# A change to a kernel

A Trainium2 kernel in raw Bass. Each change is traced through the code before it is run; then its result is given, and at the end why.

## The inputs

From the reference program:

~~~python
D_MODEL = 1024
BATCH = 1
SEQ = 512
DEPTH = 1
HEAD_DIM = 64
NSA_HEADS = 8
NSA_KV_HEADS = 2
SWA_HEADS = 8
SWA_KV_HEADS = 2
CMP_BLOCK = 32
CMP_STRIDE = 16
CMP_HIDDEN = 256
SLC_BLOCK = 64
N_SELECT = 16
NSA_WINDOW = 512
SWA_WINDOW = 128
Q_BLOCK = 128
RMS_EPS = 1e-6
NEG = -1e30
BIG = 1e30
NSA_WIDTH = NSA_HEADS * HEAD_DIM
SWA_WIDTH = SWA_HEADS * HEAD_DIM
KV_NSA = NSA_KV_HEADS * HEAD_DIM
KV_SWA = SWA_KV_HEADS * HEAD_DIM
SPLIT_SIZES = (NSA_WIDTH, 2 * KV_NSA, 2 * KV_NSA, 2 * KV_NSA, 3 * NSA_HEADS, NSA_WIDTH,
               SWA_WIDTH, 2 * KV_SWA, SWA_WIDTH, 2 * D_MODEL)
D_IN = sum(SPLIT_SIZES)
DEPTH_2 = 2
N_MIXERS = 2
N_A = (DEPTH_2 + 1) // 2
N_B = DEPTH_2 // 2
N_META = 16
EXPAND = 2
E_CONV = EXPAND * D_MODEL
CONV_WIDTH = 3
E_MLSTM = EXPAND * D_MODEL
N_HEADS = 4
DV = E_MLSTM // N_HEADS
DK = DV // 2
QK = N_HEADS * DK
CHUNK = 64
_drawn_inputs = setup_inputs
def setup_inputs(seed=0):
    out = dict(first_inputs(seed))
    for name, value in second_inputs(seed + 1).items():
        if name != "x":
            out[name + "_2"] = value
    return out
def setup_inputs(seed=0):
    import zlib
    import numpy as np
    out = dict(_drawn_inputs(seed))
    spreads = {}
    factors = {'b_ada': 2.928, 'pe_cmp_k': 45.209, 'pe_cmp_v': 8.0, 'mlstm_head_norm_w_2': 4.69}
    for name, (base, spread) in spreads.items():
        noise = np.random.default_rng([zlib.crc32(name.encode()), seed]).standard_normal(out[name].shape)
        drawn = base * np.exp(spread * noise) if base else spread * noise
        out[name] = __import__('jax').numpy.asarray(drawn.astype(out[name].dtype))
    for name, factor in factors.items():
        out[name] = (out[name] * factor).astype(out[name].dtype)
    return out
~~~

## The kernel

This version passes the check below. Parts that the changes do not touch are left out, as marked.

~~~python
import numpy as np
import concourse.bass as bass
from concourse import mybir
from concourse.alu_op_type import AluOpType as ALU
from contextlib import ExitStack, contextmanager
F32 = mybir.dt.float32
F32R = mybir.dt.float32r
ACT = mybir.ActivationFunctionType
AX = mybir.AxisListType
P = 128
D = 1024
KD = D // P
T1 = 512
META = 16
T2 = META + T1
EPS = 1e-6
NEG = -1e30
DH = 64
NH = 8
QT = T1 // P
NPAIR = NH // 2
CB, CS = 32, 16
NC = (T1 - CB) // CS + 1
WINDOW = 128
LH = 4
# ... lines 26 to 28 left out
TB1 = [(0, 0, T1)]
TB2 = [(0, 0, META + 256), (1, META + 256, 256)]
STILES = [(0, META)] + [(META + P * j, P) for j in range(T1 // P)]
N_ADA = 8
N_PROJ, N_CMP, N_ATT, N_WO, N_OUT = 8, 4, 16, 4, 4
N_CIN, N_COUT, N_MLSTM = 32, 8, 40
STAGES = dict(proj=N_PROJ, cmp=N_CMP, att=N_ATT, wo=N_WO, out=N_OUT,
              cin=N_CIN, cout=N_COUT, mlstm=N_MLSTM)
START = {}
for _name, _n in STAGES.items():
    START[_name] = sum(v for k, v in list(STAGES.items())[:len(START)])
N_CHUNKS = sum(STAGES.values())
SMALL = [("c", KD), ("b_ada", 24), ("g_pre", KD), ("g_post", KD), ("w_gate", 24 * KD), ("sinks", NH),
         ("w_k2", 2 * P), ("w_v2", 2 * DH), ("norm_w", 3 * KD), ("conv_w", 3 * KE), ("head_w", KE),
         ("mgate_b", 1), ("pe", 2 * CB)]
class Counter:
    def __init__(self, name, sem, known):
        self.name, self.sem, self.known, self.n = name, sem, known, 0
        self.loop, self.outer, self.loops = None, 0, {}
    def enter(self, loop):
        self.loop, self.outer, self.n = loop, self.n, 0
# ... lines 50 to 52 left out
        self.loop = None
class Engine:
    def __init__(self, eng, counters, known, points):
        self.e, self.counters, self.known, self.points = eng, counters, known, points
        self.own = counters[0]
        self.loop = None
# ... lines 59 to 63 left out
        self.loop = name
        with self.e.bass.Fori(0, count, 1, engines=[self.e.engine]) as i:
# ... lines 66 to 69 left out
        self.loop, self.i = None, 0
    def done(self, ins, point=None, counter=None):
        c = counter or self.own
        ins.then_inc(c.sem, 1)
        c.n += 1
        if point:
            self.points[point] = (c.name, c.loop, c.n)
        return ins
    def value(self, name, loop, local, lag=0):
        if loop is None:
            return local
        first, per, trips = self.known["loops"][name, loop]
# ... lines 82 to 85 left out
    def wait(self, point, lag=0):
        if point in self.known["points"]:
            name, loop, local = self.known["points"][point]
            self.e.wait_ge(self.known["sems"][name], self.value(name, loop, local, lag))
        else:
            assert not self.known["points"], point
    def after_own(self):
        if self.known["points"]:
            self.e.wait_ge(self.own.sem, self.value(self.own.name, self.loop, self.own.n))
def build(nc, known, wstream, w_ada, smalls, x_t, meta_t, w_mgate, out_t):
    points, ctx = {}, ExitStack()
    with ctx:
        def sb(name, shape, dt=F32, stack=ctx, side="left"):
            return stack.enter_context(nc.sbuf_tensor(name, [P] + list(shape), dt, side=side))
        def psum(name, shape):
            return ctx.enter_context(nc.psum_tensor(name, [P] + list(shape), F32))
        def sem(name):
            return ctx.enter_context(nc.semaphore(name))
# ... lines 104 to 108 left out
        s_x2 = sem("x_again")
        s_const = sem("const")
        s_ada = [sem(f"ada{i}") for i in range(N_ADA)]
        s_out = sem("out_stored")
        s_pe, s_chunk, s_act, s_dve = sem("pe"), sem("pe_chunk"), sem("act"), sem("dve")
        known["sems"] = dict(pe=s_pe, chunk=s_chunk, act=s_act, dve=s_dve)
        lin = [psum("lin0", [2, 512]), psum("lin1", [2, 512])]
        aux = [psum(f"aux{i}", [512]) for i in range(4)]
# ... lines 117 to 119 left out
        xhi = sb("x_hi", [KD, T2], F32R)
        xlo = sb("x_lo", [KD, T2], F32R)
        res = sb("residual", [KD, T2])
        ident = sb("ident", [P])
        ones = sb("ones", [P])
        tmp = sb("tmp", [2, T2])
# ... lines 126 to 131 stand in the diff
        def small_of(name):
            start = 0
            for other, n in SMALL:
                if other == name:
                    return small_c[:, start:start + n]
                start += n
        norm_c = small_of("norm_w").rearrange("p (a k) -> p a k", a=3)
        conv_c = small_of("conv_w").rearrange("p (k w) -> p k w", w=3)
        head_c, mb_c, c_in, bada = (small_of(n) for n in ("head_w", "mgate_b", "c", "b_ada"))
        gpre, gpost, sink_c = (small_of(n) for n in ("g_pre", "g_post", "sinks"))
        wg = small_of("w_gate").rearrange("p (k n) -> p k n", k=KD)
        w2k = small_of("w_k2").rearrange("p (k n) -> p k n", k=2)
        w2v = small_of("w_v2").rearrange("p (k n) -> p k n", k=2)
        pe_c = small_of("pe").rearrange("p (s b) -> p s b", s=2)
        one, stage_c, stage_d = ExitStack(), ExitStack(), ExitStack()
        def sb1(name, shape, dt=F32):
            return sb(name, shape, dt, one)
        K_C, V_C, K_S, V_S, K_W, V_W, Q_B, K_B, V_B = 4, 5, 6, 7, 8, 9, 10, 14, 15
        o_tok = sb1("o_tok", [2, 2, P])
        dist = sb1("dist", [T1])
        dist_w = sb1("dist_w", [2 * P])
        dist_c = sb1("dist_c", [QT, 32])
        c_hi = sb1("c_hi", [KD, 2], F32R)
        c_lo = sb1("c_lo", [KD, 2], F32R)
        mod = sb1("mod", [24])
        scale_c = sb1("scale_c", [KD])
        gate = sb1("gates", [QT, 24])
# ... lines 159 to 179 left out
        cin = sb("cmp_in", [CB // 2, 2, NC], stack=stage_c)
# ... lines 181 to 184 left out
        m_a = sb1("merge_a", [KD, T1])
        m_b = res
        stage_d.close()
        stage_e = ExitStack()
        yhi = sb("y_hi", [KD, T1], F32R, stage_e, "right")
        ylo = sb("y_lo", [KD, T1], F32R, stage_e, "right")
        stage_e.close()
        one.close()
        two, conv, ml = ExitStack(), ExitStack(), ExitStack()
        vhi = sb("conv_hi", [KE, T2], F32R, conv)
        vlo = sb("conv_lo", [KE, T2], F32R, conv)
        cb = sb("conv_b", [T2], stack=conv)
        cc = sb("conv_c_gate", [T2], stack=conv)
        cv = sb("conv_in", [2 + T2], stack=conv)
        cy = sb("conv_y", [T2], stack=conv)
        cz = sb("conv_tanh", [T2], stack=conv)
        conv.close()
# ... lines 202 to 213 left out
        ucur = sb2("u_head", [len(STILES)])
        head_row = sb2("head_row", [P])
        hcur = sb2("head_w_cur", [4])
        rows = sb2("gate_rows", [7, T2])
        ml.close()
        wm = sb("w_mgate_raw", [KD, P], stack=two)
        wm_hi = sb("w_mgate_hi", [KD, P], F32R, two)
        wm_lo = sb("w_mgate_lo", [KD, P], F32R, two)
        two.close()
        loops = {}
        pe_n, ch_n = Counter("pe", s_pe, known), Counter("chunk", s_chunk, known)
        act_n, dve_n = Counter("act", s_act, known), Counter("dve", s_dve, known)
        block = ctx.enter_context(nc.Block())
        @block.sync
        def _(eng):
            eng.dma_start(small_c[:], smalls).then_inc(s_small, 16)
            for c in range(N_ADA):
                eng.dma_start(ada_w[:, c, :], w_ada[c, :, :]).then_inc(s_ada[c], 16)
            for h in range(2):
                eng.dma_start(raw[h][:], wstream[h, :, :]).then_inc(raw_full[h], 16)
# ... lines 234 to 239 left out
            eng.dma_start(raw[0][:], wstream[N_CHUNKS, :, :]).then_inc(raw_full[0], 16)
            eng.wait_ge(s_out, 16 * KD)
        @block.gpsimd
        def _(eng):
            eng.memset(ident[:], 0.0).then_inc(s_const, 1)
            eng.memset(ones[:], 1.0).then_inc(s_const, 1)
            eng.memset(mask[:], 0.0).then_inc(s_const, 1)
            eng.memset(eps[:], EPS).then_inc(s_const, 1)
            for h in range(NH):
                eng.memset(slopes[:, h:h + 1], 2.0 ** -(8.0 * (h + 1) / NH)).then_inc(s_const, 1)
# ... lines 250 to 268 left out
            with eng.bass.Fori(0, N_CHUNKS // 2, 1, engines=[eng.engine]) as i:
                for h in range(2):
                    eng.wait_ge(s_hi, i * 2 + (h + 1))
                    eng.tensor_tensor(wlo[h][:], raw[h][:], whi[h][:].bitcast(F32), ALU.subtract).then_inc(s_lo, 1)
            eng.wait_ge(s_hi, N_CHUNKS + 1)
            eng.tensor_tensor(wlo[0][:], raw[0][:], whi[0][:].bitcast(F32), ALU.subtract).then_inc(s_lo, 1)
        def chunk_lands_and_splits(a, per, first):
            h = first % 2
            a.e.wait_ge(raw_full[h], a.i * (8 * per) + 16 * (first // 2 + 1) if per else 16 * (first // 2 + 1))
            if per:
                a.e.wait_ge(s_chunk, a.i * per + (N_ADA + first - 1))
            elif first > 1:
                a.e.wait_ge(s_chunk, N_ADA + first - 1)
            a.e.activation(whi[h][:], raw[h][:], ACT.Copy).then_inc(s_hi, 1)
        def all_chunks(a, stage):
            a.e.wait_ge(s_chunk, N_ADA + START[stage] + STAGES[stage])
        def chunk_ready(t, per, first):
            t.e.wait_ge(s_lo, t.i * per + (first + 1) if per else first + 1)
        def group(t, half, col, stride, kts, outs, hi_of, lo_of, point=None, chunk_end=False, ks=None, ready=None):
            ks = range(kts) if ks is None else ks
            n = 3 * ks[0]
            for k in ks:
# ... lines 291 to 293 left out
                for w, x in ((whi, hi_of), (whi, lo_of), (wlo, hi_of)):
                    for o, (_, t0, cnt) in outs:
                        ins = t.e.matmul(o, w[half][:, c0:c0 + P], x(k, t0, cnt), start=(n == 0),
# ... lines 297 to 304 left out
        def x_lo(k, t0, n):
            return xlo[:, k, t0:t0 + n]
        def norm_squares_act(a, nm, src, t0, n, tiles, ready=None):
            for k in range(tiles):
                if ready:
                    a.wait(f"{ready}{k}")
# ... lines 311 to 339 stand in the diff
                v.wait(f"{nm}_hi{k}")
                v.done(v.e.tensor_tensor(xlo[:, k, 0:n], tmp[:, k % 2, 0:n], xhi[:, k, 0:n].bitcast(F32), ALU.subtract),
                       f"{nm}_lo{k}")
            for k in range(KD):
                v.after_own()
                v.done(v.e.scalar_tensor_tensor(tmp[:, k % 2, 0:n], src(k, t0, n), weight(k), rstd[:, 0:n],
                                                ALU.mult, ALU.mult), f"{nm}_n{k}")
                if k >= 1:
                    low(k - 1)
            low(KD - 1)
        def norm_high_act(a, nm, n):
            for k in range(KD):
                a.wait(f"{nm}_n{k}")
                a.done(a.e.activation(xhi[:, k, 0:n], tmp[:, k % 2, 0:n], ACT.Copy), f"{nm}_hi{k}")
        def residual(k, t0, n):
# ... lines 355 to 363 left out
        U_COL = 300
# ... lines 365 to 368 left out
        def _(eng):
            t = Engine(eng, [pe_n, ch_n], known, points)
            def ada_group(half, col, out, point, chunk_end):
                n = 0
                for k in range(KD):
                    c0 = k * 256 + col
                    for w, x in ((whi, c_hi), (whi, c_lo), (wlo, c_hi)):
                        ins = eng.matmul(out, w[half][:, c0:c0 + P], x[:, k, :], start=(n == 0), stop=(n == 3 * KD - 1))
# ... lines 377 to 379 left out
            for c in range(N_ADA):
                t.wait(f"ada{c}")
                for j in (2 * c, 2 * c + 1):
                    ins = eng.matmul(aux[0][:, j:j + 1], ada_acc[:, c, P * (j % 2):P * (j % 2) + P], ones[:, 0:1],
                                     start=True, stop=True)
# ... lines 385 to 390 stand in the diff
                    for g in range(2):
                        j = 2 * c + g
                        t.wait(f"proj_ev{(j - 2) % 8}", 0 if j >= 2 else 1)
                        group(t, c % 2, g * P, 256, KD, lin_outs(g, TB1), x_hi, x_lo, f"proj_g{j}", g == 1,
                              ready="n0b_lo" if j == 0 else None)
            t.wait("wg_split")
            for i in range(QT):
                n = 0
                for k in range(KD):
                    for x, w in ((xhi, wg_hi), (xlo, wg_hi), (xhi, wg_lo)):
                        ins = eng.matmul(aux[1][:, 24 * i:24 * i + 24], x[:, k, P * i:P * i + P], w[:, k, :],
# ... lines 402 to 410 left out
            for src in range(2):
                t.wait(f"cin_lo{src}")
# ... lines 413 to 522 left out
            for c in range(N_OUT):
                chunk_ready(t, 0, START["out"] + c)
                for g in range(2):
                    j = 2 * c + g
                    if j >= 2:
                        t.wait(f"out_ev{j - 2}")
                    else:
                        t.wait(f"wo_ev{14 + j}")
# ... lines 531 to 538 stand in the diff
                    for g in range(2):
                        j = 2 * c + g
                        t.wait(f"cin_ev{(j - 2) % 8}", 0 if j >= 2 else 1)
                        group(t, c % 2, g * P, 256, KD, lin_outs(g, TB2), x_hi, x_lo, f"cin_g{j}", g == 1)
# ... lines 543 to 545 left out
            with t.trips("cout", 2):
                for c in range(4):
                    chunk_ready(t, 4, START["cout"] + c)
# ... lines 549 to 563 stand in the diff
                    for c in chunks:
                        chunk_ready(t, 10, START["mlstm"] + c)
                        for g in range(2):
                            j = 2 * c + g
                            t.wait(f"ml_ev{j - 2}" if j >= 2 else f"mlo_ev{6 + j}", 0 if j >= 2 else 1)
                            group(t, c % 2, g * P, 256, KD, lin_outs(g, TB2), x_hi, x_lo, f"ml_g{j}", g == 1)
                            if g == 0 and after_first:
                                after_first()
# ... lines 572 to 578 stand in the diff
                                   start=True, stop=True)
                for j, (s0, ln) in enumerate(STILES):
                    ins = eng.matmul(aux[3][0:ln, U_COL + j:U_COL + j + 1], rows[0:LH, 4, s0:s0 + ln],
                                     head_row[0:LH, 0:1], start=True, stop=True)
                t.done(ins, "bc")
# ... lines 584 to 587 left out
                for q, (b, t0, n, j) in enumerate(SBLOCKS):
                    s0, ln = STILES[j]
                    if q >= 4:
                        t.wait(f"st_ev{q - 4}")
                    for k in range(2):
                        ins = eng.matmul(aux[q % 4][0:ln, 0:n], qk[:, 2 + k, s0:s0 + ln], qk[:, k, t0:t0 + n],
# ... lines 594 to 597 left out
                for j, (s0, ln) in enumerate(STILES):
                    t.wait(f"vtk{j - 4}" if j >= 4 else f"st_ev{len(SBLOCKS) - 1}")
                    for vt in range(4):
                        ins = eng.transpose(aux[j % 4][0:ln, P * vt:P * vt + P], v_T[:, vt, s0:s0 + ln], ident[:])
                    t.done(ins, f"vtr{j}")
                projections(range(5, 6))
                t.wait(f"vtk{len(STILES) - 1}")
                for x in range(5):
                    for b, t0, n in TB2:
# ... lines 607 to 610 left out
                        for j in js:
                            s0, ln = STILES[j]
                            f = max(s0, t0)
                            w = ones[0:ln, :] if x == 0 else v_tok[0:ln, j, P * (x - 1):P * x]
                            ins = eng.matmul(h_banks(x)[b][:, f - t0:n], w, att[0:ln, j, f:t0 + n],
# ... lines 616 to 621 stand in the diff
                          lambda k, t0, n: glo[:, k, t0:t0 + n], f"mlo_g{j}", j % 4 == 3, **more)
                chunk_ready(t, 10, START["mlstm"] + 8)
                for j in range(2):
# ... lines 625 to 628 left out
                for j in range(2, KD):
                    if j == 4:
                        chunk_ready(t, 10, START["mlstm"] + 9)
# ... lines 632 to 637 stand in the diff
            a = Engine(eng, [act_n], known, points)
            act = eng.activation
            eng.dma_start(res[:, :, META:T2], x_t).then_inc(s_x, 16)
            eng.dma_start(res[:, :, 0:META], meta_t).then_inc(s_x, 16)
# ... lines 642 to 654 left out
            for src in range(2):
                a.wait(f"cin_sum{src}")
                a.done(act(cin_hi[src][:], cin[:], ACT.Copy), f"cin_hi{src}")
            for src in range(2):
                for j in range(2):
                    c = 2 * src + j
                    chunk_lands_and_splits(a, 0, START["cmp"] + c + 1)
                    eng.wait_ge(s_chunk, N_ADA + START["cmp"] + c + 1)
# ... lines 663 to 665 left out
            with a.trips("att", NPAIR):
# ... lines 667 to 674 left out
                for s in range(2 * QT):
# ... lines 676 to 686 left out
                    if c in (0, 1, 2):
                        if g == 1:
                            eng.wait_ge(s_chunk, a.i * 4 + (N_ADA + START["att"] + c + 1))
# ... lines 690 to 707 left out
            eng.dma_start(res[:, :, META:T2], x_t).then_inc(s_x2, 16)
            for c in range(N_OUT):
                chunk_lands_and_splits(a, 0, START["out"] + c + 1)
                for g in range(2):
                    j = 2 * c + g
                    if g == 0:
# ... lines 714 to 726 stand in the diff
                else:
                    a.wait(point)
            with a.trips("cin", 8):
                for c in range(4):
                    u = c // 2
                    chunk_lands_and_splits(a, 4, START["cin"] + c + 1)
                    if c % 2 == 0:
                        for g, dst in ((0, cb), (1, cc)):
                            slot_full("cin", 4, c, g, f"cin_g{2 * c}")
                            a.wait(f"conv_lo{1 - u}", 0 if u else 1)
# ... lines 737 to 753 stand in the diff
            eng.dma_start(wm[:], w_mgate).then_inc(s_x2, 16)
            a.wait("rows_f")
            a.done(act(rows[0:LH, 2, :], rows[0:LH, 1, :], ACT.Abs))
            a.after_own()
            a.done(act(rows[0:LH, 2, :], rows[0:LH, 2, :], ACT.Exp, scale=-1.0))
            a.after_own()
            a.done(act(rows[0:LH, 2, :], rows[0:LH, 2, :], ACT.Ln, bias=1.0), "rows_ln")
            with a.trips("mlstm", LH):
# ... lines 762 to 775 left out
                for c in range(8):
# ... lines 777 to 787 left out
                    if c == 1:
                        a.wait("masked")
                        for j, (s0, ln) in enumerate(STILES):
# ... lines 791 to 793 left out
                            a.done(act(att[0:ln, j, s0:s0 + ln], att[0:ln, j, s0:s0 + ln], ACT.Exp,
                                       bias=ucur[0:ln, j:j + 1]), f"decay{j}")
# ... lines 796 to 804 left out
                    if c == 7:
                        for k in range(4):
                            if k == 2:
                                gate_tanh(2)
                            if k == 3:
                                gate_tanh(3)
# ... lines 811 to 819 stand in the diff
                eng.dma_start(out_t[P * k:P * k + P, :], res[:, k, META:T2]).then_inc(s_out, 16)
            loops.update({("act", k): v for k, v in act_n.loops.items()})
        @block.vector
        def _(eng):
            v = Engine(eng, [dve_n], known, points)
            tt, ts, stt, copy = eng.tensor_tensor, eng.tensor_scalar, eng.scalar_tensor_tensor, eng.tensor_copy
# ... lines 826 to 837 left out
            for c in range(N_ADA):
                eng.wait_ge(s_ada[c], 16)
                for k in range(KD):
# ... lines 841 to 843 left out
                    else:
                        v.after_own()
# ... lines 846 to 853 stand in the diff
            v.done(stt(scale_c[:], mod[:, 8:16], 1.0, gpre[:], ALU.add, ALU.mult))
            def low(k):
                v.wait(f"n0b_hi{k}")
                v.done(stt(xlo[:, k, 0:T1], tmp[:, k % 2, 0:T1], mod[:, k:k + 1], xhi[:, k, 0:T1].bitcast(F32),
# ... lines 858 to 865 left out
            def tile_full(stage, per, c, last, point):
                if last:
                    eng.wait_ge(s_chunk, v.i * per + (N_ADA + START[stage] + c + 1) if per
                                else N_ADA + START[stage] + c + 1)
                else:
                    v.wait(point)
# ... lines 872 to 878 left out
            for src in range(2):
                if src:
                    v.wait(f"cin_hi{src - 1}")
# ... lines 882 to 891 left out
                v.wait(f"cin_hi{src}")
# ... lines 893 to 993 left out
            for k in range(KD):
# ... lines 995 to 999 left out
                v.done(stt(sq[:, 0, 0:T1], m_b[:, k, META:T2], 1.0, lin[1][:, 0, :], ALU.add, ALU.mult), f"wo_ev{2 * k + 1}")
                v.after_own()
                v.done(tt(tmp[:, 1, 0:T1], tmp[:, 0, 0:T1], sq[:, 0, 0:T1], ALU.add), f"y{k}")
                v.wait(f"y_hi{k}")
# ... lines 1004 to 1019 stand in the diff
                    f = bass.ds(v.i * 2 + u, 1)
                    v.wait(f"cin_ev{4 * u + 1}")
                    v.wait(f"cin_g{4 * u + 2}")
                    v.after_own()
                    for b, t0, n in TB2:
# ... lines 1025 to 1045 stand in the diff
                    r = bass.ds(v.i * 4 + c, 1)
# ... lines 1047 to 1059 stand in the diff
            v.wait("mgates")
            for b, t0, n in TB2:
                v.done(ts(rows[0:LH, 0, t0:t0 + n], aux[b][0:LH, 0:n], mb_c[0:LH, :], None, ALU.add))
                v.done(ts(rows[0:LH, 1, t0:t0 + n], aux[b][32:32 + LH, 0:n], mb_c[32:32 + LH, :], None, ALU.add), "rows_f")
# ... lines 1064 to 1078 left out
            with v.trips("mlstm", LH):
# ... lines 1080 to 1091 left out
                v.wait(f"decay{len(STILES) - 1}")
# ... lines 1093 to 1119 left out
                    v.after_own()
                def low_g(k):
                    v.wait(f"g_hi{k}")
# ... lines 1123 to 1129 stand in the diff
                    v.after_own()
                    v.done(stt(v_T[:, k, :], v_T[:, k, :], hcur[:, k:k + 1], rstd[:], ALU.mult, ALU.mult))
# ... lines 1132 to 1142 left out
                for j in range(KD):
                    c, g = divmod(j, 4)
# ... lines 1145 to 1152 stand in the diff
            loops.update({("dve", k): val for k, val in dve_n.loops.items()})
    trips = dict(proj=2, att=NPAIR, cin=8, cout=2, mlstm=LH)
    return points, {k: (first, per, trips[k[1]]) for k, (first, per) in loops.items()}
def lay_out(i):
# ... lines 1157 to 1163 left out
    def per_partition(a):
        return np.ascontiguousarray(a.reshape(-1, P).T)
    i = {k: np.asarray(a) for k, a in i.items()}
    ada, win = i['w_ada'][0], i['w_in'][0]
    q_a, kv3, g_n, z_a, q_b, kv_b, z_b, m_a, m_b = np.split(win, [512, 1280, 1304, 1816, 2328, 2584, 3096, 4120], axis=1)
# ... lines 1169 to 1183 left out
    for h in range(LH):
        a, b = slice(DK * h, DK * (h + 1)), slice(DV * h, DV * (h + 1))
        out.append(chunks(np.concatenate([q[:, a], k[:, a], v[:, b], o[:, b], z[:, b]], 1), 256))
        out.append(chunks(i['mlstm_out_w_2'][0][b], 512))
    out.append(np.zeros((1, P, CHUNK), np.float32))
    stream = np.concatenate(out, 0)
    assert stream.shape == (N_CHUNKS + 1, P, CHUNK)
    w_mgate = np.zeros((D, P), np.float32)
    w_mgate[:, 0:LH], w_mgate[:, 32:32 + LH] = g[:, :LH], g[:, LH:]
    mgate_b = np.zeros((P, 1), np.float32)
    mgate_b[0:LH, 0], mgate_b[32:32 + LH, 0] = i['mlstm_gate_b_2'][0, :LH], i['mlstm_gate_b_2'][0, LH:]
    def tiles(w):
        return np.ascontiguousarray(w.reshape(-1, P, w.shape[1]).transpose(1, 0, 2))
    def twice(a):
        return np.concatenate([a, a], 0)
    w2k = i['w_cmp_k2'][0]
    small = dict(
        c=per_partition(i['c']), b_ada=per_partition(i['b_ada']), g_pre=per_partition(i['g_pre']),
        g_post=per_partition(i['g_post']), w_gate=tiles(g_n), sinks=np.broadcast_to(i['sinks'], (P, NH)),
        w_k2=tiles(np.concatenate([w2k, w2k], 1)), w_v2=tiles(i['w_cmp_v2'][0]),
        norm_w=np.concatenate([per_partition(i['norm_w_2'][0]), per_partition(i['norm_w_2'][1]),
                               per_partition(i['final_norm_w_2'])], 1),
        conv_w=i['conv_w_2'][0].reshape(3, KE, P).transpose(2, 1, 0), head_w=per_partition(i['mlstm_head_norm_w_2']),
        mgate_b=mgate_b, pe=np.concatenate([twice(i['pe_cmp_k'][0].T), twice(i['pe_cmp_v'][0].T)], 1))
    smalls = np.concatenate([small[n].reshape(P, width) for n, width in SMALL], 1)
    return dict(wstream=stream, w_ada=np.ascontiguousarray(chunks(ada[:, :2 * D], 256)), smalls=smalls,
                x_t=tiles(i['x'][0].T), meta_t=tiles(i['meta_tokens_2'].T), w_mgate=tiles(w_mgate))
def kernel(**inputs):
    import concourse.bacc as _bacc
    from concourse import mybir as _mybir
    from concourse.bass_utils import run_bass_kernel_spmd as _run
    arrays = lay_out(inputs)
    known = dict(points={}, loops={}, sems={})
    for _ in range(2):
        nc = _bacc.Bacc("TRN2", target_bir_lowering=False, num_devices=1)
        args = {n: nc.dram_tensor(n, a.shape, _mybir.dt.from_np(a.dtype), kind="ExternalInput").ap()
                for n, a in arrays.items()}
        out = nc.dram_tensor("out_t", (D, T1), _mybir.dt.float32, kind="ExternalOutput").ap()
        points, loops = build(nc, known, out_t=out, **args)
        known = dict(points=points, loops=loops, sems={})
    r = _run(nc, [arrays], core_ids=[0])
    return np.ascontiguousarray(r.results[0]["out_t"].T).reshape(1, T1, D)
~~~

## The check

Each version is built for the chip and then run in the instruction-level simulator with its race detector on. The run must end, and the outputs must be finite and agree with the reference within bounds. A version can fail by a data race, a semaphore race, a deadlock, NaN or inf, wrong values, a read of memory that it has not written, or a refusal by the build. The simulator fills memory that was never written with NaN and refuses most reads of bytes that still belong to an earlier tile. The race detector takes semaphore waits and drains, with what follows from them, as order. Queue order serves between TensorE's matmuls and transposes, except in the row-tile case below; on another engine it does not order a compute instruction's write after an earlier compute instruction's read, whatever the distance. It also counts as data races, when nothing orders them, two engines on one PSUM bank and 32-partition quadrant, reads included; two matmuls from different row tiles of one tiling mode into one bank and quadrant; and two Pool instructions in which different Q7 cores both read or both write the same 16 partitions, the cores being counted from each operand's start partition. A wait on an engine's compute instruction covers its earlier compute instructions. Most reads of SBUF or PSUM bytes last written under another tensor's name are refused, padding included.

## Change 1, to the kernel above

~~~diff
--- before.py
+++ after.py
@@ -126,6 +126,7 @@
         sq = sb("squares", [2, T2])
         ssum = sb("square_sum", [T2])
         rstd = sb("rstd", [T2])
+        rcol = sb("rstd_columns", [len(STILES)])
         mask = sb("mask", [P])
         eps = sb("eps", [1])
         small_c = sb("small_inputs", [sum(n for _, n in SMALL)])
@@ -311,29 +312,52 @@
                 if k >= 2:
                     a.wait(f"{nm}_add{k - 2}")
                 a.done(a.e.activation(sq[:, k % 2, 0:n], src(k, t0, n), ACT.Square), f"{nm}_sq{k}")
+        def norm_add_dve(v, nm, k, n):
+            v.wait(f"{nm}_sq{k}")
+            if k == 1:
+                v.done(v.e.tensor_tensor(ssum[:, 0:n], sq[:, 0, 0:n], sq[:, 1, 0:n], ALU.add), f"{nm}_add1")
+            elif k > 1:
+                v.after_own()
+                v.done(v.e.tensor_tensor(ssum[:, 0:n], ssum[:, 0:n], sq[:, k % 2, 0:n], ALU.add), f"{nm}_add{k}")
+            else:
+                points[f"{nm}_add0"] = (v.own.name, v.loop, v.own.n + 1)
         def norm_adds_dve(v, nm, n, tiles):
             for k in range(tiles):
-                v.wait(f"{nm}_sq{k}")
-                if k == 1:
-                    v.done(v.e.tensor_tensor(ssum[:, 0:n], sq[:, 0, 0:n], sq[:, 1, 0:n], ALU.add), f"{nm}_add1")
-                elif k > 1:
-                    v.after_own()
-                    v.done(v.e.tensor_tensor(ssum[:, 0:n], ssum[:, 0:n], sq[:, k % 2, 0:n], ALU.add), f"{nm}_add{k}")
-                else:
-                    points[f"{nm}_add0"] = (v.own.name, v.loop, v.own.n + 1)
-        def norm_total_pe(t, nm, tbs, tiles, banks=(2, 3)):
+                norm_add_dve(v, nm, k, n)
+        def token_tiles(tbs):
+            return [(j, s0 - (META if tbs is TB1 else 0), ln) for j, (s0, ln) in enumerate(STILES)
+                    if j or tbs is TB2]
+        def total_columns(t, src, tbs, bank_of, first=True, last=True):
+            for j, t0, ln in token_tiles(tbs):
+                ins = t.e.matmul(bank_of(j)[0:ln, j:j + 1], src[:, t0:t0 + ln], ones[:, 0:1], start=first, stop=last)
+            return ins
+        def norm_total_pe(t, nm, tbs, tiles, bank=2):
             t.wait(f"{nm}_add{tiles - 1}")
-            for (b, t0, n), bank in zip(tbs, banks):
-                t.done(t.e.matmul(aux[bank][:, 0:n], ones[:], ssum[:, t0:t0 + n], start=True, stop=True),
-                       f"{nm}_tot{b}")
-        def norm_root_act(a, nm, tbs, width, banks=(2, 3)):
-            for (b, t0, n), bank in zip(tbs, banks):
-                a.wait(f"{nm}_tot{b}")
-                a.done(a.e.activation(rstd[:, t0:t0 + n], aux[bank][:, 0:n], ACT.Sqrt, bias=eps[:], scale=1.0 / width),
-                       f"{nm}_root")
-        def norm_invert_dve(v, nm, n):
+            t.done(total_columns(t, ssum, tbs, lambda j: aux[bank]), f"{nm}_tot")
+        def column_parts(tbs):
+            return [(P, 1, len(STILES))] + ([(META, 0, 1)] if tbs is TB2 else [])
+        def norm_root_act(a, nm, tbs, width, bank=2):
+            a.wait(f"{nm}_tot")
+            for rows_, c0, c1 in column_parts(tbs):
+                a.done(a.e.activation(rcol[0:rows_, c0:c1], aux[bank][0:rows_, c0:c1], ACT.Sqrt, bias=eps[0:rows_, :],
+                                      scale=1.0 / width), f"{nm}_root")
+        sum_banks = aux + [lin[0][:, 1, :]]
+        def norm_invert_dve(v, nm, tbs):
             v.wait(f"{nm}_root")
-            v.done(v.e.reciprocal(rstd[:, 0:n], rstd[:, 0:n]), f"{nm}_rstd")
+            for rows_, c0, c1 in column_parts(tbs):
+                v.done(v.e.reciprocal(rcol[0:rows_, c0:c1], rcol[0:rows_, c0:c1]), f"{nm}_inv")
+        def norm_spread_pe(t, nm, tbs, banks=(2, 3)):
+            t.wait(f"{nm}_inv")
+            for j, t0, ln in token_tiles(tbs):
+                b = max(b for b, first, _ in tbs if first <= t0)
+                o = t0 - tbs[b][1]
+                ins = t.e.matmul(aux[banks[b]][:, o:o + ln], rcol[0:ln, j:j + 1].to_broadcast([ln, P]), ident[0:ln, 0:ln],
+                                 start=True, stop=True)
+            t.done(ins, f"{nm}_spread")
+        def norm_rstd_dve(v, nm, tbs, banks=(2, 3)):
+            v.wait(f"{nm}_spread")
+            for b, t0, n in tbs:
+                v.done(v.e.tensor_copy(rstd[:, t0:t0 + n], aux[banks[b]][:, 0:n]), f"{nm}_rstd")
             v.after_own()
         def norm_apply_dve(v, nm, src, t0, n, weight):
             def low(k):
@@ -385,6 +409,8 @@
                 t.done(ins, None, ch_n)
                 if c == N_ADA // 2:
                     norm_total_pe(t, "n0", TB1, KD)
+                if c == N_ADA - 2:
+                    norm_spread_pe(t, "n0", TB1)
             with t.trips("proj", 2):
                 for c in range(4):
                     chunk_ready(t, 4, START["proj"] + c)
@@ -531,8 +557,13 @@
                     group(t, c % 2, g * P, 256, KD, lin_outs(g, TB1), lambda k, t0, n: yhi[:, k, t0:t0 + n],
                           lambda k, t0, n: ylo[:, k, t0:t0 + n], f"out_g{j}", g == 1)
             norm_total_pe(t, "n1", TB1, KD)
-            norm_total_pe(t, "n2", TB2, KD)
-            t.wait(f"n2b_lo{KD - 1}")
+            norm_spread_pe(t, "n1", TB1)
+            for k in range(KD):
+                t.wait(f"n2_sq{k}")
+                t.done(total_columns(t, sq[:, k % 2, :], TB2, lambda j: sum_banks[j], k == 0, k == KD - 1),
+                       f"n2_part{k}" if k < KD - 1 else "n2_tot")
+            norm_spread_pe(t, "n2", TB2)
+            t.wait(f"u_lo{KD - 1}")
             with t.trips("cin", 8):
                 for c in range(4):
                     chunk_ready(t, 4, START["cin"] + c)
@@ -549,15 +580,16 @@
                     t.wait(f"cout_ev{(c - 2) % 4}", 0 if c >= 2 else 1)
                     group(t, c % 2, 0, P, KE, lin_outs(c % 2, TB2), lambda k, t0, n: vhi[:, k, t0:t0 + n],
                           lambda k, t0, n: vlo[:, k, t0:t0 + n], None, True)
-            norm_total_pe(t, "n3", TB2, KD)
-            t.wait(f"n3b_lo{KD - 1}")
+            norm_total_pe(t, "n3", TB2, 4)
+            norm_spread_pe(t, "n3", TB2)
             t.wait("wm_split")
-            for b, t0, n in TB2:
-                m = 0
-                for k in range(KD):
-                    for w, x in ((wm_hi, xhi), (wm_hi, xlo), (wm_lo, xhi)):
+            m = 0
+            for k in range(KD):
+                t.wait(f"n3b_lo{k}")
+                for w, x in ((wm_hi, xhi), (wm_hi, xlo), (wm_lo, xhi)):
+                    for b, t0, n in TB2:
                         ins = eng.matmul(aux[b][:, 0:n], w[:, k, :], x[:, k, t0:t0 + n], start=(m == 0), stop=(m == 3 * KD - 1))
-                        m += 1
+                    m += 1
             t.done(ins, "mgates")
             with t.trips("mlstm", LH):
                 def projections(chunks, after_first=None):
@@ -572,7 +604,7 @@
                 projections(range(1))
                 t.wait("rows_done")
                 t.wait("head_row")
-                t.wait("hn_root", 1)
+                t.wait("hn_rstd", 1)
                 for x in range(2):
                     for b, t0, n in TB2:
                         eng.matmul(aux[2 * x + b][:, 0:n], head_row[0:LH, :], rows[0:LH, 5 + x, t0:t0 + n],
@@ -616,6 +648,7 @@
                                              start=(j == 0), stop=(j == js[-1]))
                         t.done(ins, f"h{q}")
                 projections(range(6, 7), after_first=lambda: norm_total_pe(t, "hn", TB2, 4))
+                norm_spread_pe(t, "hn", TB2)
                 projections(range(7, 8))
                 def out_tile(j, **more):
                     group(t, (j // 4) % 2, (j % 4) * P, 512, 4, lin_outs(j % 2, TB2), lambda k, t0, n: ghi[:, k, t0:t0 + n],
@@ -632,6 +665,7 @@
                     t.wait(f"mlo_ev{j - 2}")
                     out_tile(j)
             norm_total_pe(t, "n4", TB1, KD)
+            norm_spread_pe(t, "n4", TB1)
             loops.update({(c.name, k): v for c in (pe_n, ch_n) for k, v in c.loops.items()})
         @block.scalar
         def _(eng):
@@ -714,13 +748,21 @@
                         a.wait(f"out_g{j}")
                     else:
                         eng.wait_ge(s_chunk, N_ADA + START["out"] + c + 1)
+                    if j >= 2:
+                        a.wait(f"n1_add{j - 2}")
+                    a.done(act(sq[:, g, 0:T1], lin[g][:, 0, 0:T1], ACT.Square, scale=0.5), f"n1_sq{j}")
                     a.done(act(m_a[:, j, :], lin[g][:, 0, 0:T1], ACT.Copy, scale=0.5), f"out_ev{j}")
-            a.after_own()
-            norm_squares_act(a, "n1", lambda k, t0, n: m_a[:, k, 0:n], 0, T1, KD)
             norm_root_act(a, "n1", TB1, D)
-            norm_squares_act(a, "n2", residual, 0, T2, KD, "x1_")
-            norm_root_act(a, "n2", TB2, D)
-            norm_high_act(a, "n2b", T2)
+            for k in range(KD):
+                a.wait(f"x1_{k}")
+                a.done(act(xhi[:, k, :], res[:, k, :], ACT.Copy, scale=norm_c[:, 0, k:k + 1]), f"u_hi{k}")
+                if k >= 2:
+                    a.wait(f"n2_part{k - 2}")
+                a.done(act(sq[:, k % 2, :], res[:, k, :], ACT.Square), f"n2_sq{k}")
+            a.wait("n2_tot")
+            for j, (_, ln) in enumerate(STILES):
+                a.done(act(rcol[0:ln, j:j + 1], sum_banks[j][0:ln, j:j + 1], ACT.Sqrt, bias=eps[0:ln, :], scale=1.0 / D),
+                       "n2_root")
             def slot_full(stage, per, c, g, point):
                 if g == 1:
                     eng.wait_ge(s_chunk, a.i * per + (N_ADA + START[stage] + c + 1))
@@ -737,17 +779,18 @@
                             for b, t0, n in TB2:
                                 a.done(act(dst[:, t0:t0 + n], lin[g][:, b, 0:n], ACT.Copy), f"cin_ev{2 * c + g}")
                     else:
-                        slot_full("cin", 4, c, 1, None)
-                        for b, t0, n in TB2:
-                            a.done(act(cz[:, t0:t0 + n], lin[1][:, b, 0:n], ACT.Tanh, scale=0.5), f"conv_th{u}")
+                        a.wait(f"cin_ev{4 * u + 3}")
+                        a.done(act(sq[:, 0, :], cz[:], ACT.Tanh, scale=0.5), f"conv_th{u}")
                         a.wait(f"conv{u}")
                         a.done(act(vhi[:, bass.ds(a.i * 2 + u, 1), :].rearrange("p a n -> p (a n)"), tmp[:, u, :], ACT.Copy),
                                f"conv_hi{u}")
             with a.trips("cout", 2):
                 for c in range(4):
                     chunk_lands_and_splits(a, 4, START["cout"] + c + 1)
-            a.wait("cout_ev3")
-            norm_squares_act(a, "n3", residual, 0, T2, KD)
+                    a.wait(f"cout_ev{c}")
+                    a.wait(f"n3_add{(c - 2) % 4}", 0 if c >= 2 else 1)
+                    a.done(act(sq[:, c % 2, :], res[:, bass.ds(a.i * 4 + c, 1), :].rearrange("p a n -> p (a n)"), ACT.Square),
+                           f"n3_sq{c}")
             norm_root_act(a, "n3", TB2, D)
             norm_high_act(a, "n3b", T2)
             all_chunks(a, "cout")
@@ -811,9 +854,13 @@
                             a.wait(f"g{k}")
                             a.done(act(ghi[:, k, :], gbuf[k % 2], ACT.Copy), f"g_hi{k}")
                 chunk_lands_and_splits(a, 10, START["mlstm"] + 9)
-                chunk_lands_and_splits(a, 10, START["mlstm"] + 10)
-            a.wait("mlo_ev7")
-            norm_squares_act(a, "n4", residual, META, T1, KD)
+                for k in range(KD):
+                    if k == 4:
+                        chunk_lands_and_splits(a, 10, START["mlstm"] + 10)
+                    a.wait(f"mlo_ev{k}")
+                    if k >= 2:
+                        a.wait(f"n4_add{k - 2}")
+                    a.done(act(sq[:, k % 2, 0:T1], res[:, k, META:T2], ACT.Square), f"n4_sq{k}")
             norm_root_act(a, "n4", TB1, D)
             for k in range(KD):
                 a.wait(f"out_t{k}")
@@ -846,8 +893,9 @@
                         v.done(stt(ada_acc[:, c, :], w, c_in[:, k:k + 1], ada_acc[:, c, :], ALU.mult, ALU.add), f"ada{c}")
                 if c == N_ADA // 2 - 1:
                     norm_adds_dve(v, "n0", T1, KD)
-                if c == N_ADA - 2:
-                    norm_invert_dve(v, "n0", T1)
+                if c == N_ADA - 3:
+                    norm_invert_dve(v, "n0", TB1)
+            norm_rstd_dve(v, "n0", TB1)
             eng.wait_ge(s_chunk, N_ADA)
             v.done(tt(mod[:, 0:16], aux[0][:, 0:16], bada[:, 0:16], ALU.add))
             v.after_own()
@@ -1004,16 +1052,24 @@
                 v.done(tt(ylo[:, k, :], tmp[:, 1, 0:T1], yhi[:, k, :].bitcast(F32), ALU.subtract), f"y_lo{k}")
             v.done(tt(gpost[:], gpost[:], mod[:, 16:24], ALU.mult))
             norm_adds_dve(v, "n1", T1, KD)
-            norm_invert_dve(v, "n1", T1)
+            norm_invert_dve(v, "n1", TB1)
+            norm_rstd_dve(v, "n1", TB1)
             eng.wait_ge(s_x2, 16)
+            def low_u(k):
+                v.wait(f"u_hi{k}")
+                v.done(stt(xlo[:, k, :], res[:, k, :], norm_c[:, 0, k:k + 1], xhi[:, k, :].bitcast(F32),
+                           ALU.mult, ALU.subtract), f"u_lo{k}")
             for k in range(KD):
                 v.after_own()
                 v.done(stt(tmp[:, k % 2, 0:T1], m_a[:, k, :], gpost[:, k:k + 1], rstd[:, 0:T1], ALU.mult, ALU.mult))
                 v.after_own()
                 v.done(tt(res[:, k, META:T2], res[:, k, META:T2], tmp[:, k % 2, 0:T1], ALU.add), f"x1_{k}")
-            norm_adds_dve(v, "n2", T2, KD)
-            norm_invert_dve(v, "n2", T2)
-            norm_apply_dve(v, "n2b", residual, 0, T2, lambda k: norm_c[:, 0, k:k + 1])
+                if k:
+                    low_u(k - 1)
+            low_u(KD - 1)
+            norm_invert_dve(v, "n2", TB2)
+            norm_rstd_dve(v, "n2", TB2)
+            v.done(tt(ssum[:], rstd[:], rstd[:], ALU.mult))
             v.done(eng.memset(cv[:, 0:2], 0.0))
             with v.trips("cin", 8):
                 for u in range(2):
@@ -1025,21 +1081,28 @@
                         v.done(tt(cv[:, 2 + t0:2 + t0 + n], cc[:, t0:t0 + n], lin[0][:, b, 0:n], ALU.mult),
                                f"cin_ev{4 * u + 2}")
                     v.after_own()
+                    v.done(tt(cv[:, 2:2 + T2], cv[:, 2:2 + T2], ssum[:], ALU.mult))
+                    v.after_own()
                     v.done(ts(cy[:], cv[:, 0:T2], flat(conv_c[:, f, 0:1]), None, ALU.mult))
                     for w in (1, 2):
                         v.after_own()
                         v.done(stt(cy[:], cv[:, w:w + T2], flat(conv_c[:, f, w:w + 1]), cy[:], ALU.mult, ALU.add))
                     v.after_own()
                     v.done(tt(cy[:], cy[:], cb[:], ALU.mult))
+                    v.after_own()
+                    v.done(tt(cy[:], cy[:], rstd[:], ALU.mult))
+                    tile_full("cin", 4, 2 * u + 1, True, None)
+                    for b, t0, n in TB2:
+                        v.done(tt(cz[:, t0:t0 + n], rstd[:, t0:t0 + n], lin[1][:, b, 0:n], ALU.mult),
+                               f"cin_ev{4 * u + 3}")
                     v.wait(f"conv_th{u}")
-                    for b, t0, n in TB2:
-                        v.done(stt(cz[:, t0:t0 + n], cz[:, t0:t0 + n], 1.0, lin[1][:, b, 0:n], ALU.add, ALU.mult),
-                               f"cin_ev{4 * u + 3}")
+                    v.done(stt(cz[:], sq[:, 0, :], 1.0, cz[:], ALU.add, ALU.mult))
                     v.after_own()
                     v.done(stt(tmp[:, u, :], cy[:], 0.5, cz[:], ALU.mult, ALU.mult), f"conv{u}")
                     v.wait(f"conv_hi{u}")
                     v.done(tt(flat(vlo[:, f, :]), tmp[:, u, :], flat(vhi[:, f, :]).bitcast(F32), ALU.subtract),
                            f"conv_lo{u}")
+            v.done(eng.memset(ssum[:], 0.0))
             with v.trips("cout", 2):
                 for c in range(4):
                     tile_full("cout", 4, c, True, None)
@@ -1047,13 +1110,16 @@
                     for b, t0, n in TB2:
                         v.done(tt(flat(res[:, r, t0:t0 + n]), flat(res[:, r, t0:t0 + n]), lin[c % 2][:, b, 0:n], ALU.add),
                                f"cout_ev{c}")
-            norm_adds_dve(v, "n3", T2, KD)
-            norm_invert_dve(v, "n3", T2)
-            norm_apply_dve(v, "n3b", residual, 0, T2, lambda k: norm_c[:, 1, k:k + 1])
+                    v.wait(f"n3_sq{c}")
+                    v.after_own()
+                    v.done(tt(ssum[:], ssum[:], sq[:, c % 2, :], ALU.add), f"n3_add{c}")
             eng.wait_ge(s_x2, 32)
             v.done(copy(wm_hi[:], wm[:]))
             v.after_own()
             v.done(tt(wm_lo[:], wm[:], wm_hi[:].bitcast(F32), ALU.subtract), "wm_split")
+            norm_invert_dve(v, "n3", TB2)
+            norm_rstd_dve(v, "n3", TB2)
+            norm_apply_dve(v, "n3b", residual, 0, T2, lambda k: norm_c[:, 1, k:k + 1])
             v.done(eng.memset(rows[0:LH, 5, :], 0.0))
             v.done(eng.memset(ucur[:], 0.0))
             row = [rows[0:LH, r, :] for r in range(7)]
@@ -1123,7 +1189,8 @@
                     v.done(tt(glo[:, k, :], gbuf[k % 2], ghi[:, k, :].bitcast(F32), ALU.subtract), f"g_lo{k}")
                 z_gate(0)
                 v.done(stt(oz[:, 0, :], oz[:, 0, :], 1.0, sq[:, 1, :], ALU.add, ALU.mult))
-                norm_invert_dve(v, "hn", T2)
+                norm_invert_dve(v, "hn", TB2)
+                norm_rstd_dve(v, "hn", TB2)
                 z_gate(1)
                 v.done(stt(oz[:, 1, :], oz[:, 1, :], 1.0, sq[:, 1, :], ALU.add, ALU.mult))
                 for k in range(4):
@@ -1145,8 +1212,9 @@
                     tile_full("mlstm", 10, 8 + c, g == 3, f"mlo_g{j}")
                     for b, t0, n in TB2:
                         v.done(tt(res[:, j, t0:t0 + n], res[:, j, t0:t0 + n], lin[j % 2][:, b, 0:n], ALU.add), f"mlo_ev{j}")
-            norm_adds_dve(v, "n4", T1, KD)
-            norm_invert_dve(v, "n4", T1)
+                    norm_add_dve(v, "n4", j, T1)
+            norm_invert_dve(v, "n4", TB1)
+            norm_rstd_dve(v, "n4", TB1)
             for k in range(KD):
                 v.done(stt(res[:, k, META:T2], res[:, k, META:T2], norm_c[:, 2, k:k + 1], rstd[:, 0:T1],
                            ALU.mult, ALU.mult), f"out_t{k}")
~~~

### Trace

1. The diff in order:
- `rcol` added, [128, 5] fp32.
- Norm helpers rewritten: `total_columns` writes token sums as columns of a PSUM bank, ACT roots into `rcol`, DVE inverts, `norm_spread_pe` writes aux[2]/aux[3], and `norm_rstd_dve` copies to `rstd`.
- PE, n0: spread at c == 6.
- PE, n1/n2: n2 partial sums in aux[0..3] and `lin[0][:, 1, :]`; cin waits `u_lo7`.
- PE, n3 and the mgates loop: total waits `n3_add3`; `mgates` iterates k outside, blocks inside.
- PE, mlstm: `hn_rstd` wait, hn spread; n4 spread.
- ACT, out: squares straight from lin; `u_hi`, `n2_sq`, five roots.
- ACT, cin: tanh from `cz` into `sq[:, 0]`. ACT, cout: `n3_sq` inside the loop.
- ACT, n4: squares inside mlstm.
- DVE: n0 invert at c == 5; `low_u`; `ssum = rstd*rstd`; cin scaling; cout adds; the `s_x2 >= 32` wait and wm split moved ahead of the n3 invert and apply; hn and n4 copies.

2. Shapes of the column scheme. For TB2, `token_tiles` gives t0 = 0, 16, 144, 272, 400 with ln = 16, 128, 128, 128, 128. Blocks start at 0 and 272, so `b` is 0, 0, 0, 1, 1 and `o` is 0, 16, 144, 0, 128. Bank widths are 272 and 256 columns, at most 512. For TB1, j = 1..4 with t0 = 0, 128, 256, 384. `column_parts` touches [128, 1:5] and, for TB2, [16, 0:1], which are exactly the cells the matmuls write. The spread computes sum over k of rcol[k]·I[k, n] = rcol[n] on all 128 output partitions. This closes by value.

3. Do several `start=True` matmuls in one bank destroy each other? By the Trainium skill's PSUM page, `first_mm` clears bits and not data over the bank, so single-shot columns survive. The n2 sums do accumulate over k, but each of the five columns has its own bank, and nothing else runs on PE between k = 0 and k = 7. That closes on `lambda j: sum_banks[j]`.

4. n0 order. PE total at c == 4 waits `n0_add7`, made by DVE after c == 3. DVE at c == 5 waits `n0_root`; PE at c == 6 waits `n0_inv`; the DVE copy waits `n0_spread` after its loop. No cycle appears. `ident` now has an early reader on PE; PE's wait on `s_const` is in lines left out, so that order cannot be decided here.

5. Out and n1. ACT at j = 2 waits `n1_add0`, which stands for add1, which needs `n1_sq1`; this is already issued. `sq[:, 0]` is written after `out_g0`. `m_a[:, 7]` is written after `n1_sq7`, so could DVE read it early? DVE waits `n1_root`, a later ACT instruction than `out_ev7`, so it is covered.

6. n2. ACT k = 0: wait `x1_0`, write `xhi`, then `sq[:, 0]`. k = 2 waits `n2_part0`, PE's read of that slot. k = 7 waits `n2_part5`. DVE `low_u(k-1)` waits `u_hi{k-1}`, which needs only `x1_{k-1}` and older parts. aux[2], read by DVE for n1's rstd, is rewritten only after `n2_sq0`, hence after `x1_0`. ACT's read of `lin[0]` bank 1 precedes `n2_inv`, which PE waits on before cin. `rstd` is rewritten after `n2_root`, which follows every `x1` read. Closed.

7. cin algebra. The raw projections lack `rstd`. The product cc·h is multiplied by `ssum` = rstd², the convolution by `cb` and `rstd`, and z by `rstd` in `cz`. The tanh and the final 0.5 factor follow, so values agree. ACT waits `cin_ev{4u+3}` and writes `sq[:, 0]`; its previous reader, the DVE `stt`, precedes `conv{u}`, which ACT already waited for. `cz` is rewritten after `conv_hi` of the previous half. For u = 0, PE's j = 4 waits `cin_ev2` and j = 5 waits `cin_ev3`, both DVE steps that need only chunk 1. No cycle. Is `ssum` cleared after its last read? The final `v.wait(conv_hi1)` covers that read before the memset.

8. cout. Trip 0, c = 0: ACT splits the next chunk first, then waits `cout_ev0`, then squares. DVE adds `res`, waits `n3_sq0`, adds to `ssum`. PE needs chunk c + 1 split, done at the start of ACT's step c. At c = 2 ACT waits `n3_add0`; in trip 1, c = 0 waits trip 0's `n3_add2`. At the last step, `n3_add3` of trip 1 releases PE's n3 total. No cycle inside the loop.

9. After cout: does the moved wm wait still have a producer that can reach it? DVE now runs, in order:
`eng.wait_ge(s_x2, 32)`, the wm copy, `wm_split`, `norm_invert_dve(v, "n3", TB2)`, `norm_rstd_dve`, then `norm_apply_dve(v, "n3b", ...)`.
The increments of `s_x2` in the printed lines are `eng.dma_start(res[:, :, META:T2], x_t).then_inc(s_x2, 16)` before the out stage and `eng.dma_start(wm[:], w_mgate).then_inc(s_x2, 16)`. The first raises it to 16, matching DVE's earlier wait for 16. The second is needed for 32.

10. Where does ACT issue the second DMA? The hunk's ACT lines end with
`norm_root_act(a, "n3", TB2, D)`, `norm_high_act(a, "n3b", T2)`, `all_chunks(a, "cout")`,
and the next printed line is `eng.dma_start(wm[:], w_mgate)`. The old-side hunk covers lines 737 to 753, and the DMA line follows at 754, so nothing lies between.
`norm_high_act` at k = 0 executes `a.wait("n3b_n0")`. That point is set only by the `scalar_tensor_tensor` in `norm_apply_dve`, on DVE, behind the `s_x2 >= 32` wait.

11. Running it: PE finishes the n3 total, ACT writes `rcol` and signals `n3_root`, then waits for DVE's `n3b_n0`. DVE sits at `s_x2` = 16, waiting for 32. The DMA that adds the other 16 sits behind ACT's wait. PE waits `n3_inv` in the n3 spread, also behind DVE. Could the value come from elsewhere? Before the change DVE ran `norm_apply_dve` for n3b first, so ACT could pass `norm_high_act` and issue the DMA; the move reverses this. A further `s_x2` increment in an omitted line would make the wait for 32 stop meaning that wm landed, which the passing version needs.

12. Remaining places, briefly. mgates: each bank's first matmul comes at m == 0 and its last at 23, in separate banks. The `n3b_lo{k}` waits are per tile. hn: PE's first trip waits `hn_rstd` with lag 1, and the spread waits `hn_inv`, while DVE waits `hn_spread` before z_gate(1); consistent in the printed lines. n4: ACT squares after `mlo_ev{k}`, and the add in each trip restarts at k == 1, so the last trip's total stands. None of these is reached.

13. Weighing. The ident order is undecided and would be only a possible race. The wait between DVE and ACT after cout is certain on every schedule: DVE needs the wm DMA, and ACT issues it only after `n3b_n` from DVE. The forecast is a hang at the n3 norm.

Verdict before the run: it deadlocks (chance of passing: 3 in 100).

### Result

The version deadlocked.

~~~text
DeadlockException: Deadlock detected!
simulate(): machine quiescent with 40 timeline(s) still parked — deadlock:
  core 0 I-142: parked on SemWait { wait: SyncWait { sync_type: semaphore, id: 102, ant_name: Some("chunk_hi"), wait_mode: sem_ge_reg, wait_value: None, wait_reg: Some("Pool_tmp_139") }, receive_overhead_ns: 35 }
  core 0 I-2605: parked on SemWait { wait: SyncWait { sync_type: semaphore, id: 120, ant_name: Some("dve"), wait_mode: sem_ge_imm, wait_value: Some(1139), wait_reg: None }, receive_overhead_ns: 29 }
  core 0 I-4530: parked on SemWait { wait: SyncWait { sync_type: semaphore, id: 120, ant_name: Some("dve"), wait_mode: sem_ge_imm, wait_value: Some(1142), wait_reg: None }, receive_overhead_ns: 8 }
[cut]
~~~

## Trying a fix

Steps 10 and 11 found it. The gap from `dve` 1139 to 1142 matches PE's `n3_inv` and ACT's `n3b_n0`: two `rstd` copies, then one `stt`. Pool's `chunk_hi` wait starves behind ACT. The cut message hides DVE. Issuing ACT's DMA earlier keeps DVE's early `wm` split.

~~~diff
--- before.py
+++ after.py
@@ -792,8 +792,8 @@
                     a.done(act(sq[:, c % 2, :], res[:, bass.ds(a.i * 4 + c, 1), :].rearrange("p a n -> p (a n)"), ACT.Square),
                            f"n3_sq{c}")
+            all_chunks(a, "cout")
+            eng.dma_start(wm[:], w_mgate).then_inc(s_x2, 16)
             norm_root_act(a, "n3", TB2, D)
             norm_high_act(a, "n3b", T2)
-            all_chunks(a, "cout")
-            eng.dma_start(wm[:], w_mgate).then_inc(s_x2, 16)
             a.wait("rows_f")
             a.done(act(rows[0:LH, 2, :], rows[0:LH, 1, :], ACT.Abs))
~~~

The DMA now needs only PE's finished cout chunks, so `s_x2` reaches 32 before ACT waits for `n3b_n0`. `wm` likely shares bytes with the closed conv tensors; `all_chunks` covers PE's reads, and ACT's `n3_add` waits cover DVE's uses and its wait for 16. No count or space changes. The remaining risk is a fault in the mLSTM part that the hang hid, so a pass is likely but not certain. Chance of passing: 80 in 100.

The patched version passed the check.

The patched version passes, which confirms the cycle; it was not run on a chip. The patch cures the fault: DVE's early `wm` split and PE's `n3b_lo{k}` streaming stay. Having `all_chunks(a, "cout")` before the n3 root adds no order: ACT's last wait for `cout_ev3` already follows DVE's wait for the same chunk count. Two claims of the fix are too strong. The load needs more than PE's chunks, since it also follows ACT's waits on DVE in the cout loop, none of which needs the load. It is only issued before ACT waits for `n3b_n0`; `s_x2` may reach 32 during that wait, which is enough. That `wm` shares bytes with the closed conv tensors is a guess at left-out lines, marked as likely. The change's other hunks were not tested alone.

## Why change 1 failed

The code gives the rule: an increment cannot come from behind a wait that needs it. Before the change, DVE ran the n3b apply ahead of its wait for 32, so ACT could pass `norm_high_act(a, "n3b", T2)` and issue the `wm` load. A chip would hang too (not run); the Trainium skill's hang page names unsatisfiable semaphore waits.

The trace in hindsight. The forecast of a hang was right, and steps 9 to 11 decided it. Step 7 is false in "both DVE steps that need only chunk 1": DVE first waits `cin_ev1`, which ACT evacuates from chunk 0, and `cin_ev3` follows the product with `cb`, also from chunk 0. It also names the wrong wait for `sq[:, 0]`: ACT waits for `conv{u}` only after the tanh of that half, and the earlier `stt` is covered by the previous half's `conv{1 - u}`. Its finding of no cycle is unaffected. Step 4 rested on left-out lines for `ident`; the patch leaves that spread alone and the patched version passed the detector, so the doubt closes for the simulator. Step 12 relied on printed lines alone for hn; that code too is unchanged in the patched version, which passed.

To carry over. When a semaphore wait is moved earlier on one engine, find the instruction that makes the increment it needs (for a DMA, the one that issues it) and check whether that instruction must first pass, directly or through other engines, a wait on work now queued behind the moved wait.
